# A change to a kernel

A Trainium2 kernel in raw Bass. Each change is traced through the code before it is run; then its result is given, and at the end why.

## The inputs

From the reference program:

~~~python
D_MODEL = 1024
BATCH = 1
SEQ = 256
DEPTH = 1
N_MEM = 256
GDN_HEADS = 4
GDN_DK = 128
GDN_DV = 128
GDN_CONV = 4
GDN_CHUNK = 64
DIFF_HEADS = 4
DIFF_DQK = 64
DIFF_DV = 2 * DIFF_DQK
Q_BLOCK = 128
XA_HEADS = 4
XA_DH = D_MODEL // XA_HEADS
N_EXPERTS = 32
TOP_K = 4
D_FF = D_MODEL
SWIGLU_ALPHA = 1.702
SWIGLU_LIMIT = 7.0
MOE_BLOCK = 128
LN_EPS = 1e-5
RMS_EPS = 1e-6
DEEPNORM_ALPHA = (2 * DEPTH) ** 0.25
DEEPNORM_BETA = (8 * DEPTH) ** -0.25
GDN_QK_W = GDN_HEADS * GDN_DK
GDN_V_W = GDN_HEADS * GDN_DV
DIFF_QK_W = DIFF_HEADS * 2 * DIFF_DQK
DIFF_V_W = DIFF_HEADS * DIFF_DV
MIX_WIDTH = GDN_V_W + DIFF_V_W
IN_SIZES = (GDN_QK_W, GDN_QK_W, GDN_V_W, GDN_V_W, GDN_HEADS, GDN_HEADS, DIFF_QK_W, DIFF_QK_W, DIFF_V_W)
IN_COLS = sum(IN_SIZES)
kernel_name = 'hybrid_gdn_diffattn_memxattn_moe_deepnorm'
~~~

The reference program's inputs, by name, type and shape:

~~~text
x: float32 [1, 256, 1024]
mem: float32 [1, 256, 1024]
w_in: float32 [1, 1024, 3592]
gdn_conv_w: float32 [1, 4, 1, 1536]
gdn_a_log: float32 [1, 4]
gdn_dt_bias: float32 [1, 4]
gdn_norm_w: float32 [1, 128]
diff_lq1: float32 [1, 64]
diff_lk1: float32 [1, 64]
diff_lq2: float32 [1, 64]
diff_lk2: float32 [1, 64]
diff_norm_w: float32 [1, 128]
w_out: float32 [1, 1024, 1024]
ln1_g: float32 [1, 1024]
ln1_b: float32 [1, 1024]
xa_wq: float32 [1, 1024, 1024]
xa_wk: float32 [1, 1024, 1024]
xa_wv: float32 [1, 1024, 1024]
xa_wo: float32 [1, 1024, 1024]
ln2_g: float32 [1, 1024]
ln2_b: float32 [1, 1024]
router_w: float32 [1, 1024, 32]
router_b: float32 [1, 32]
exp_w_gate: float32 [1, 32, 1024, 1024]
exp_b_gate: float32 [1, 32, 1024]
exp_w_up: float32 [1, 32, 1024, 1024]
exp_b_up: float32 [1, 32, 1024]
exp_w_down: float32 [1, 32, 1024, 1024]
exp_b_down: float32 [1, 32, 1024]
ln3_g: float32 [1, 1024]
ln3_b: float32 [1, 1024]
~~~

## The kernel

This version passes the check below. Parts that the changes do not touch are left out, as marked.

~~~python
from contextlib import ExitStack
import numpy as np
import concourse.bass as bass
from concourse import mybir
F32 = mybir.dt.float32
I32 = mybir.dt.int32
ALU = mybir.AluOpType
ACT = mybir.ActivationFunctionType
AX_X = mybir.AxisListType.X
P = 128
D_MODEL = 1024
SEQ = 256
TB = SEQ // P
KC = D_MODEL // P
HALF = D_MODEL // 2
# ... lines 16 to 30 left out
N_EXPERTS = 32
TOP_K = 4
CAP = 32
# ... lines 34 to 39 left out
K_ID, K_IOTA, K_UT, K_US, K_ONE, K_CM, K_SOLVE = 0, 128, 192, 320, 448, 576, 960
# ... lines 41 to 49 left out
    last = light.pop()
# ... lines 51 to 81 left out
def unit_table():
# ... lines 83 to 91 left out
    u += [("U0", "A"), ("U1", "A"), ("WT", "A"), ("sc2_0", "D"), ("sc2_1", "D"), ("S", "A"), ("O0", "A"), ("aT1", "A")]
# ... lines 93 to 97 left out
    u += [("xs3", "D"), ("vm2", "A"), ("bT", "A"), ("pT0", "A"), ("pT1", "A"), ("vm3", "A"), ("pT2", "A"), ("oT0", "A")]
# ... lines 99 to 104 left out
UNIT_AT = {name: i for i, (name, _) in enumerate(UNITS)}
# ... lines 106 to 113 left out
def emptied(name):
    at = UNIT_AT[name]
    engine = UNITS[at][1]
    return engine, sum(e == engine for _, e in UNITS[:at + 1])
# ... lines 118 to 124 left out
N_ATT = len(ATTENTION_LOADS)
SLOTS = 6
G0, U0, G1, U1, D0, D1 = range(6)
ROLE_INPUT = ["exp_w_gate", "exp_w_up", "exp_w_gate", "exp_w_up", "exp_w_down", "exp_w_down"]
# ... lines 129 to 134 stand in the diff
    ctx = ExitStack()
    with ctx:
        def sb(name, cols, dt=F32, rows=P):
            return ctx.enter_context(nc.sbuf_tensor(name, [rows, cols], dt))
        def sem(name):
            return ctx.enter_context(nc.semaphore(name))
# ... lines 141 to 148 stand in the diff
                     ("tail_mem", 1024),
                     ("conv_in", CONV_CHUNKS * (SEQ + PAD))]
        main = sb("main", sum(cols for _, cols in main_cols))
        region, start = {}, {}
# ... lines 153 to 168 stand in the diff
        memT = memT_mem[:, :].rearrange("p (k t) -> p k t", k=KC)
        cin = conv_in[:, :].rearrange("p (c t) -> p c t", c=CONV_CHUNKS)
        cout = conv_out[:, :].rearrange("p (c t) -> p c t", c=CONV_CHUNKS)
        qn, kn, vT = cout[:, 0:4, :], cout[:, 4:8, :], cout[:, 8:12, :]
        def pairs(mem, at, n=PAIRS):
            return mem[:, at:at + n * P].rearrange("p (g s) -> p g s", g=n)
# ... lines 175 to 177 left out
        LT, M1, AT, kbg, vbeta = pairs(lt_mem, 0), pairs(m1_mem, 0), pairs(at_mem, 0), pairs(kv_mem, 0), pairs(kv_mem, 1024)
        ktail, qd = pairs(tail_mem, 0, 4), pairs(tail_mem, 512, 4)
        gB, diff, vnew = M1, LT, pairs(lt_mem, 0, 4)
        sq_mem = kv_mem
        sq = sq_mem.rearrange("p (c t) -> p c t", c=8)
        sz3 = sz[:, :].rearrange("p (b n) -> p b n", b=TB)
        dqk3 = dqk[:, :].rearrange("p (k t) -> p k t", k=KC)
        dv3 = dv[:, :].rearrange("p (b n) -> p b n", b=TB)
        km3 = km[:, :].rearrange("p (k t) -> p k t", k=KC)
        vm3 = vm[:, :].rearrange("p (b n) -> p b n", b=TB)
        dp = [vm[:, 768 * i:768 * (i + 1)].rearrange("p (c n) -> p c n", c=2) for i in range(2)]
        aT = xT_mem[:, 0:4 * 384].rearrange("p (h n) -> p h n", h=4)
        o_flat = m1_mem
        od_sb = conv_out[:, 2048:3072]
        xp = kv_mem[:, :].rearrange("p (h b m) -> p h b m", h=4, b=TB)
        pT = mem_mem[:, :].rearrange("p (h m t) -> p h m t", h=4, m=TB)
        oT = conv_in[:, 0:2048].rearrange("p (k t) -> p k t", k=KC)
        ident = kst[:, K_ID:K_ID + P]
# ... lines 196 to 202 left out
        key_col, expert_id, minus_id = (ranks[:, c:c + 1] for c in (R_KEYCOL, R_E, R_MINUS_E))
        block_mask = ln_mem[:, S_BLOCK:S_BLOCK + 4]
        solved = ln_mem[:, S_EYE:S_EYE + 256].rearrange("p (j r) -> p j r", j=8)
        factor = conv_out[:, 0:1024].rearrange("p (r k) -> p r k", r=32)
# ... lines 207 to 213 stand in the diff
            at[0] += n
            return small[:, at[0] - n:at[0]]
        columns = take(80)
        convw = columns[:, 0:48]
# ... lines 218 to 242 left out
        filling, own_key, rank, position = (take(1)[0:N_EXPERTS, :] for _ in range(4))
# ... lines 244 to 249 left out
        assert at[0] <= 704
# ... lines 251 to 255 left out
        columns_raw = sz[0:80, 0:128]
        lam_raw = vm[:, 0:256]
        gnw = vm[:, 256:384]
        dnw = km[:, 0:128]
        w_ba = dqk[:, 0:256].rearrange("p (k n) -> p k n", k=KC)
        ba_parts = dqk[:, 256:512]
        ba_pick = dqk[:, 512:520]
# ... lines 263 to 265 left out
        keys, at_rank, through_position, at_position = (
            conv_in[0:N_EXPERTS, at:at + n] for at, n in ((704, 32), (736, 32), (768, 32), (800, 33)))
        block_steps = conv_in[0:N_EXPERTS, 840:840 + SEQ // CAP - 1]
        mg, mu = (conv_in[:, 256 * i:256 * (i + 1)].rearrange("p (j f s) -> p j f s", j=4, f=2) for i in (4, 5))
        router_w = conv_in[:, 2048:2048 + KC * N_EXPERTS]
        router_w3 = router_w.rearrange("p (k e) -> p k e", k=KC)
        biased_w3 = at_mem[:, 0:KC * N_EXPERTS].rearrange("p (k e) -> p k e", k=KC)
        router_sums = at_mem[:, 256:256 + 2 * N_EXPERTS]
        x2T = [mem.rearrange("p (k t) -> p k t", k=KC) for mem in (at_mem, m1_mem)]
        xgT = conv_in[:, 2304:2560].rearrange("p (v h u s) -> p v h u s", v=2, h=2, u=2)
        gselT = conv_in[:, 2560:2816]
        gpad = conv_in[:, 2816:3072].rearrange("p (b c e) -> p b c e", b=TB, c=2)
# ... lines 278 to 288 stand in the diff
        banks = [ctx.enter_context(nc.psum_tensor(f"bank{i}", [P, 512], F32)) for i in range(8)]
        def bank(name):
            return banks[bank_at(name)]
        acc = [[bank(f"acc{2 * b + h}") for h in range(2)] for b in range(TB)]
        gu_bank, xgT_bank = bank("xg0"), bank("xgT0")
        guT_bank = y_bank = bank("etab")
        xg_bank = gselT_bank = bank("cum")
        unit_filled = sem("unit_filled")
        act_emptied = sem("act_emptied")
# ... lines 298 to 303 stand in the diff
        ld_ident, ld_gate = sem("ld_ident"), sem("ld_gate")
        ld_const, ld_lev, ld_mem, ld_vec, ld_ba = (sem(n) for n in ("ld_const", "ld_lev", "ld_mem", "ld_vec", "ld_ba"))
        ba_zero, ba_picked = sem("ba_zero"), sem("ba_picked")
# ... lines 307 to 310 left out
        ld_rt, ld_bias, ld_bdown = sem("ld_rt"), sem("ld_bias"), sem("ld_bdown")
        ld_cols = sem("ld_cols")
        ld_rank = sem("ld_rank")
        gu0_used = sem("gu0_used")
# ... lines 315 to 348 left out
        gu_done, gu_copied = sem("gu_done"), sem("gu_copied")
# ... lines 350 to 353 left out
        last_down = [sem(f"last_down{i}") for i in range(2)]
        sum_done, mean_ready, square_done = sem("sum_done"), sem("mean_ready"), sem("square_done")
        y_done, y_copied = sem("y_done"), sem("y_copied")
# ... lines 357 to 364 left out
        def _(sp):
            for h in range(2):
                sp.dma_start(x3[:, 0, h * HALF:(h + 1) * HALF], d["x"][0, 0:P, h * HALF:(h + 1) * HALF]).then_inc(ld_x[h], 16)
            for k in range(4):
                sp.dma_start(slots[0][:, k, :], d["w_in"][0, k * P:(k + 1) * P, C_QK:C_QK + 1024])\
                    .then_inc(ring_full[0] if k == 3 else ld_first[k], 16)
            def load_needed_later():
                sp.dma_start(kst[:, K_ID + P:N_CONST], d["consts"][:, K_ID + P:N_CONST]).then_inc(ld_const, 16)
                for i, name in enumerate(["diff_lq1", "diff_lk1", "diff_lq2", "diff_lk2"]):
                    sp.dma_start(lam_raw[:, 64 * i:64 * i + 64], d[name][0:1, :].partition_broadcast(P)).then_inc(ld_vec, 16)
                for dst, name in ((gnw, "gdn_norm_w"), (dnw, "diff_norm_w")):
                    sp.dma_start(dst, d[name][0:1, :].partition_broadcast(P)).then_inc(ld_vec, 16)
                sp.dma_start(ln_mem[:, 0:N_SOLVE], d["consts"][:, K_SOLVE:K_RANK]).then_inc(ld_lev, 16)
                sp.dma_start(mem3, d["mem"][0].rearrange("(b p) n -> p b n", p=P)).then_inc(ld_mem, 16)
                sp.dma_start(rb, d["router_b"][0:1, :].partition_broadcast(P)).then_inc(ld_rt, 16)
            for i, (name, col, cols, half) in enumerate(ATTENTION_LOADS):
                if i == 0:
                    continue
                if i == SLOTS:
                    load_needed_later()
                if i >= SLOTS:
# ... lines 386 to 402 stand in the diff
            sp.wait_ge(mix_ready, 4)
            load_role(G0, 1, odd=True)
            load_first(G0)
            load_first(U0)
            sp.wait_ge(unit_filled, UNIT_AT["xs3"] + 1)
            load_role(U0, 1, odd=True)
            load_first(G1)
            load_first(U1)
            sp.wait_ge(unit_filled, UNIT_AT["oT3"] + 1)
            load_role(G1, 1, odd=True)
            load_role(U1, 1, odd=True)
            load_role(D0, 1, odd=True)
            load_first(D0)
            load_first(D1)
            sp.wait_ge(ln_ready, 5)
            load_role(D1, 1, odd=True)
            sp.wait_ge(order_ready, 1)
# ... lines 420 to 433 stand in the diff
                sp.wait_ge(gu_done, done)
                load_role(G1, e, odd)
                load_role(U1, e, odd)
                sp.wait_ge(d0_used, done)
                load_role(D0, e, odd)
                sp.wait_ge(y_done, done)
                if last:
# ... lines 441 to 451 stand in the diff
            for h in range(2):
                cols = slice(h * HALF, (h + 1) * HALF)
                sp.wait_ge(out_ready, h + 1)
                sp.dma_start(out[0, 0:P, cols], x3[:, 0, cols]).then_inc(out_stored, 16)
            sp.wait_ge(out_stored, 64)
        @block.gpsimd
        def _(pool):
            pool.memset(dqk[:, 0:256], 0.0).then_inc(ba_zero, 1)
# ... lines 460 to 474 left out
            for q in range(4):
                rows = slice(32 * q, 32 * q + 32)
                pool.drain()
                last = pool.tensor_tensor(diag[rows, :, :], ident[rows, rows].unsqueeze(1).broadcast_to([32, PAIRS, 32]),
# ... lines 479 to 490 left out
            pool.wait_ge(ld_ln, 32)
            pool.tensor_tensor(x3[:, 1, :], x3[:, 1, :], ln_g, ALU.mult)
            pool.drain()
            pool.tensor_tensor(x3[:, 1, :], x3[:, 1, :], ln_b, ALU.add).then_inc(ln_ready, 1)
            root(6, rstd_fin[0])
# ... lines 496 to 501 stand in the diff
        def _(act):
            act.dma_start(ident, d["consts"][:, K_ID:K_ID + P]).then_inc(ld_ident, 16)
            for h in range(2):
                act.dma_start(x3[:, 1, h * HALF:(h + 1) * HALF], d["x"][0, P:SEQ, h * HALF:(h + 1) * HALF]).then_inc(ld_x[2 + h], 16)
            act.dma_start(columns_raw[0:48, :], d["gdn_conv_w"][0].rearrange("t o (c p) -> (t o c) p", p=P)).then_inc(ld_cols, 16)
            for i, name in enumerate(("ln1_g", "ln1_b", "ln2_g", "ln2_b")):
# ... lines 508 to 518 left out
            def empty(name, dst, src=None, func=ACT.Copy, **kw):
                ps = filled(name)
                act.activation(dst, ps[:, :] if src is None else src(ps), func, **kw).then_inc(act_emptied, 1)
            def as3(n):
                return lambda ps: ps[:, :].rearrange("p (g s) -> p g s", g=n)
# ... lines 524 to 534 left out
            empty("qk0", cin[:, 0:2, PAD:], as3(2))
            empty("qk1", cin[:, 2:4, PAD:], as3(2))
            silu(0)
            empty("qk2", cin[:, 4:6, PAD:], as3(2))
            silu(1)
            empty("qk3", cin[:, 6:8, PAD:], as3(2))
            silu(2)
            empty("v0", cin[:, 8:10, PAD:], as3(2))
            silu(3)
            empty("v1", cin[:, 10:12, PAD:], as3(2))
            silu(4)
            empty("z0", sz3[:, 0, :], func=ACT.Silu)
            silu(5)
            empty("z1", sz3[:, 1, :], func=ACT.Silu)
            for i in range(4):
                empty(f"ss{i}", sq_mem[:, 512 * i:512 * (i + 1)], func=ACT.Ln, bias=eps_rms)
# ... lines 551 to 574 left out
            def empty_km(i):
                empty(f"km{i}", km3[:, 2 * i:2 * i + 2, :], as3(2))
            def empty_vm(i):
                empty(f"vm{i}", vm3[:, i // 2, (i % 2) * HALF:(i % 2 + 1) * HALF])
            def empty_T(name, i, dst, gains=None):
                ps = filled(f"{name}{i}")
                tok = slice((i // 2) * P, (i // 2 + 1) * P)
                if gains is None:
                    act.activation(dst[:, 4 * (i % 2):4 * (i % 2) + 4, tok], as3(4)(ps), ACT.Copy).then_inc(act_emptied, 1)
                    return
                for j in range(4):
                    k = 4 * (i % 2) + j
                    last = act.activation(dst[:, k, tok], ps[:, j * P:(j + 1) * P], ACT.Identity,
                                          scale=gains[0][:, k:k + 1], bias=gains[1][:, k:k + 1])
                last.then_inc(act_emptied, 1)
            def diff_exp(h, c):
                i = 2 * h + c
                act.wait_ge(sm_in, i + 1)
                for q, (a, b) in enumerate(((0, P), (P, 3 * P))):
# ... lines 594 to 596 left out
            def empty_aT(h):
                empty(f"aT{h}", aT[:, h, :], lambda ps: ps[:, 0:384])
            def empty_head_out(name, dst, i, b, col):
# ... lines 600 to 603 left out
                act.activation(dst, ps[:, :], ACT.Copy).then_inc(act_emptied, 1)
# ... lines 605 to 611 left out
            empty("M64", M1[64:128, :, 0:64], lambda ps: ps[64:128, :].rearrange("p (g s) -> p g s", g=PAIRS))
# ... lines 613 to 618 left out
            for g in range(TB):
                empty(f"U{g}", u_sb[:, 4 * g:4 * g + 4, :], as3(4))
            empty("WT", wT, as3(4))
            empty("S", S_sb, as3(4))
# ... lines 623 to 633 left out
            load_gains("ln1")
            empty_vm(0)
            empty_head_out("OD0", od_sb[:, 0:512], 2, 0, 512)
            empty_head_out("OD1", od_sb[:, 512:1024], 3, 1, 512)
# ... lines 638 to 645 stand in the diff
                empty_T("x1T", i, xT, (gcol1, bcol1))
            def cross_exp(h):
                act.wait_ge(xsm_in, h + 1)
                for b in range(TB):
# ... lines 650 to 652 left out
            def empty_pT(h):
                empty(f"pT{h}", pT[:, h, :, :], as3(2))
            def empty_oT(h):
                empty(f"oT{h}", oT[:, 2 * h:2 * h + 2, :], as3(2))
            empty("xq0", dqk3[:, 0:2, :], as3(2))
            empty("xq1", dqk3[:, 2:4, :], as3(2))
            cross_exp(0)
            empty("xq2", dqk3[:, 4:6, :], as3(2))
            cross_exp(1)
            empty("xq3", dqk3[:, 6:8, :], as3(2))
# ... lines 663 to 666 left out
            act.wait_ge(y_zero, 1)
            for h in range(2):
                act.dma_start(y_sb[64 * h:64 * h + N_EXPERTS, :], d["exp_b_down"][0][:, h * HALF:(h + 1) * HALF]).then_inc(ld_bdown, 16)
            act.dma_start(router_w.rearrange("p (k e) -> p k e", k=KC),
# ... lines 671 to 677 stand in the diff
            empty_pT(2)
            empty_oT(0)
            empty_oT(1)
            empty_pT(3)
            empty_oT(2)
            empty_oT(3)
            for i in (0, 2, 1):
                empty(f"x2T{i}", x2T[i // 2][:, 4 * (i % 2):4 * (i % 2) + 4, :], as3(4))
# ... lines 686 to 688 left out
            empty("xg0", xg_sb, lambda ps: ps[:, 0:256])
            empty("xgT0", xgT, lambda ps: ps[:, 0:256].rearrange("p (v h u s) -> p v h u s", v=2, h=2, u=2))
            act.wait_ge(rt_in, 1)
            act.activation(expl, expl, ACT.Exp).then_inc(rt_exp, 1)
            empty("GT", gselT, lambda ps: ps[:, 0:256])
            def block_copies(n):
                act.wait_ge(gu_done, n + 1)
                act.activation(gu_sb, gu_bank[:, :], ACT.Copy).then_inc(gu_copied, 1)
# ... lines 697 to 699 left out
                act.activation(hT, mg, ACT.Sigmoid, scale=SWIGLU_ALPHA).then_inc(sig_ready, 1)
                act.wait_ge(gselT_done, n + 2)
                act.activation(gselT, gselT_bank[:, 0:256], ACT.Copy).then_inc(gselT_ready, 1)
                act.wait_ge(y_done, n + 1)
                act.activation(y_sb, y_bank[:, :], ACT.Copy).then_inc(y_copied, 1)
            act.wait_ge(tab_ready, 1)
            last_n = last_block_number(act)
            def last_copies():
                act.wait_ge(gselT_done, last_n + 2)
                act.activation(gselT, gselT_bank[:, 0:256], ACT.Copy).then_inc(gselT_ready, 1)
                act.wait_ge(gu_done, last_n + 1)
                act.activation(gu_sb, gu_bank[:, :], ACT.Copy).then_inc(gu_copied, 1)
                act.wait_ge(mg_ready, last_n + 1)
                act.activation(hT, mg, ACT.Sigmoid, scale=SWIGLU_ALPHA).then_inc(sig_ready, 1)
                act.wait_ge(y_done, last_n + 1)
                act.activation(y_sb, y_bank[:, :], ACT.Copy).then_inc(y_copied, 1)
            block_copies(0)
            with act.Fori(1, last_n) as n:
                block_copies(n)
            last_copies()
            for h in range(2):
                act.wait_ge(scat_done, 3 + h)
                act.activation(x3[:, 1, h * HALF:(h + 1) * HALF], acc[1][h][:, :], ACT.Copy,
                               accum_out=sums_fin[:, h:h + 1]).then_inc(sum_done, 1)
            act.wait_ge(mean_ready, 1)
            for h in range(2):
                act.activation(x3[:, 1, h * HALF:(h + 1) * HALF], acc[1][h][:, :], ACT.Square, bias=offset,
                               accum_out=sums_fin[:, h:h + 1]).then_inc(square_done, 1)
            for h in range(2):
                cols = slice(h * HALF, (h + 1) * HALF)
                act.wait_ge(out_ready, h + 3)
                act.dma_start(out[0, P:SEQ, cols], x3[:, 1, cols]).then_inc(out_stored, 16)
        @block.tensor
        def _(pe):
# ... lines 734 to 736 left out
                    wait_emptied(pe, before_in_bank(name))
                return bank(name)
            def need(*names):
                for name in names:
# ... lines 741 to 747 stand in the diff
                    last = pe.transpose(ps[:, j * P:(j + 1) * P], src[:, c * P:(c + 1) * P], ident)
                last.then_inc(unit_filled, 1)
            def channel_major(name, w, chunks, src):
                ps = begin(name)
                for j, c in enumerate(chunks):
                    for k in range(KC):
                        last = pe.matmul(ps[:, j * SEQ:(j + 1) * SEQ], w(k)[:, c * P:(c + 1) * P], src[:, k, :],
                                         start=(k == 0), stop=(k == KC - 1))
                last.then_inc(unit_filled, 1)
            def token_major(name, srcT, b, w, col, parts=()):
                ps = begin(name)
                for k in range(KC):
                    if k in dict(parts):
                        need(dict(parts)[k])
                    last = pe.matmul(ps[:, :], srcT[:, k, b * P:(b + 1) * P], w(k)[:, col:col + 512],
                                     start=(k == 0), stop=(k == KC - 1))
                last.then_inc(unit_filled, 1)
            def through(*loads):
                return lambda k: slots[loads[k // 4] % SLOTS][:, k % 4, :]
            def used_up(n, after):
                pe.wait_ge(unit_filled, UNIT_AT[after] + 1)
                pe.sem_inc(ring_used, n)
            pe.wait_ge(ld_ident, 16)
            def x_T(i):
                pe.wait_ge(ld_x[i], 16)
                transpose_block(f"xT{i}", x3[:, i // 2, :], range(4 * (i % 2), 4 * (i % 2) + 4))
# ... lines 774 to 777 left out
            for k in range(KC // 2):
# ... lines 779 to 782 left out
                for i in range(4):
                    ps = begin(f"qk{i}") if k == 0 else bank(f"qk{i}")
                    pe.matmul(ps[:, 0:SEQ], w(k)[:, 2 * i * P:(2 * i + 1) * P], xT[:, k, :], start=(k == 0), stop=False)
# ... lines 786 to 790 left out
            for i in range(4):
                ps = bank(f"qk{i}")
                for k in range(KC // 2, KC):
                    pe.matmul(ps[:, 0:SEQ], w(k)[:, 2 * i * P:(2 * i + 1) * P], xT[:, k, :], start=False, stop=(k == KC - 1))
                if i == 1:
                    pe.wait_ge(ba_copied, 1)
                    pe.wait_ge(ba_picked, 1)
                    for b in range(TB):
                        last = pe.matmul(bank("ba")[:, SEQ + 8 * b:SEQ + 8 * b + 8], ba_parts[:, b * P:(b + 1) * P], ba_pick,
                                         start=True, stop=True)
                    last.then_inc(unit_filled, 2)
                for k in range(KC):
                    last = pe.matmul(ps[:, SEQ:2 * SEQ], w(k)[:, (2 * i + 1) * P:(2 * i + 2) * P], xT[:, k, :],
                                     start=(k == 0), stop=(k == KC - 1))
                last.then_inc(unit_filled, 1)
                if i == 0:
                    pe.wait_ge(ld_ba, 16)
                    ps = begin("ba")
                    for k in range(KC):
# ... lines 810 to 968 left out
            def tokens_T(name, i, src):
                transpose_block(f"{name}{i}", src[:, i // 2, :], range(4 * (i % 2), 4 * (i % 2) + 4))
# ... lines 971 to 975 left out
            for i in range(4):
                if i == 3:
                    pe.wait_ge(ln_applied, 1)
                    tokens_T("x1T", 0, x3)
                    tokens_T("x1T", 1, x3)
                b = i // 2
                token_major(f"h{i}", xT, b, through(9, 10), (i % 2) * HALF, ((0, f"mixT{2 * b}"), (4, f"mixT{2 * b + 1}")))
            def xq_part(i, b):
                w = through(13, 14)
                ps = bank(f"xq{i}")
                for j in range(2):
                    for k in range(KC):
                        last = pe.matmul(ps[:, j * SEQ + b * P:j * SEQ + (b + 1) * P], w(k)[:, (2 * i + j) * P:(2 * i + j + 1) * P],
                                         xT[:, k, b * P:(b + 1) * P], start=(k == 0), stop=(k == KC - 1))
# ... lines 990 to 1006 left out
            tokens_T("x1T", 2, x3)
            tokens_T("x1T", 3, x3)
# ... lines 1009 to 1017 left out
            cross_scores(2)
            used_up(2, "xq3")
            cross_scores(3)
# ... lines 1021 to 1029 stand in the diff
                ps = begin(f"pT{h}")
                for m in range(2):
                    for b in range(TB):
                        last = pe.transpose(ps[:, (2 * m + b) * P:(2 * m + b + 1) * P], xp[:, h, b, m * P:(m + 1) * P], ident)
                last.then_inc(unit_filled, 1)
            def cross_out(h):
# ... lines 1036 to 1039 left out
                for j in range(2):
                    for m in range(2):
                        c = 2 * h + j
                        last = pe.matmul(ps[:, j * SEQ:(j + 1) * SEQ], vm3[:, m, c * P:(c + 1) * P], pT[:, h, m, :],
# ... lines 1044 to 1050 left out
            cross_out(0)
            cross_out(1)
            probs_T(3)
            cross_out(2)
# ... lines 1055 to 1061 stand in the diff
                                     start=(k == 0), stop=(k == KC - 1))
                return last
            arrived(15)
            ps = begin("wo0")
# ... lines 1066 to 1071 left out
            tokens_T("x2T", 0, x3)
# ... lines 1073 to 1076 left out
            tokens_T("x2T", 2, x3)
# ... lines 1078 to 1080 left out
            tokens_T("x2T", 1, x3)
            wo_steps(bank_wo3, 3, range(4, 8)).then_inc(unit_filled, 1)
            def route(ps, b, steps):
                for k in steps:
                    last = pe.matmul(ps[:, 0:N_EXPERTS], x2T[b][:, k, :], router_w3[:, k, :], start=(k == 0), stop=(k == KC - 1))
                return last
            def begin_sum(i):
                pe.matmul(begin(f"acc{i}")[:, :], alpha_eye, x3[:, i // 2, (i % 2) * HALF:(i % 2 + 1) * HALF],
# ... lines 1089 to 1093 left out
            tokens_T("x2T", 3, x3)
# ... lines 1095 to 1115 left out
            def stay_busy(ps, products):
                for _ in range(products):
                    pe.matmul(ps[:, 0:P], ident, ident, start=True, stop=True)
            def gather(ps, normalised=None):
# ... lines 1120 to 1126 stand in the diff
                            last = pe.matmul(ps[at:at + CAP, 0:256], selw[:, b, :], quarters[:, h, u, :, :],
                                             start=(b == 0), stop=(b == 1))
                return last
            def gathered_T(ps):
                for v in range(2):
                    last = pe.transpose(ps[:, v * P:(v + 1) * P], xg_sb.rearrange("p (c v) -> p v c", v=2)[:, v, :], ident)
# ... lines 1133 to 1146 left out
            def gates_T():
                pe.wait_ge(route_ready, 1)
                ps = begin("GT")
                for b in range(TB):
                    last = pe.transpose(ps[:, b * P:(b + 1) * P], gpad[:, b, :, :].rearrange("p c e -> p (c e)"), ident)
# ... lines 1152 to 1157 left out
            def xg_chunk(k):
                return xgT[:, k % 2, k // 4, k % 4 // 2, :]
            def scatter(b, final=False):
                for h in range(2):
                    last = pe.matmul(acc[b][h][:, :], gselT[64 * h:64 * h + 64, b * P:(b + 1) * P],
                                     y_sb[64 * h:64 * h + 64, :], start=False, stop=final)
                    if final:
# ... lines 1165 to 1179 stand in the diff
                        last = pe.transpose(gselT_bank[:, b * P:(b + 1) * P], gsel_rows[:, b, :], ident)
                    last.then_inc(gselT_done, 1)
                def gate_up(k):
# ... lines 1183 to 1190 stand in the diff
                for k in range(4):
                    last = gate_up(k)
                    if first and k == 0:
                        block_counts()
                last.then_inc(gu0_used, 1)
                if first:
                    block_table()
                if last_block:
# ... lines 1199 to 1204 left out
                arrived(G1)
                arrived(U1)
                for k in range(4, KC):
                    last = gate_up(k)
                last.then_inc(gu_done, 1)
                if first:
# ... lines 1211 to 1214 left out
                    pe.sem_inc(gselT_done, 1)
                    pe.wait_ge(ld_bdown, 32)
                if not last_block:
# ... lines 1218 to 1222 left out
                for j in range(4):
                    last = pe.transpose(guT_bank[:, j * P:(j + 1) * P], gu_sb.rearrange("p (c j) -> p j c", j=4)[:, j, :], ident)
                last.then_inc(guT_done, 1)
                if last_block:
# ... lines 1227 to 1232 left out
                def down(f, role):
                    arrived(role)
                    for pair in range(2):
                        if last_block and role == D1:
                            pe.wait_ge(last_down[pair], 16)
# ... lines 1238 to 1244 stand in the diff
                down(0, D0).then_inc(d0_used, 1)
                if not last_block:
                    next_gates()
                down(1, D1).then_inc(y_done, 1)
            need("xgT0")
            work(0, 0, odd=False, first=True)
            pe.wait_ge(tab_ready, 1)
            last_n = last_block_number(pe)
            with pe.Fori(1, last_n) as n:
                p = pe.value_load(itab[0:1, bass.ds(n + T_P, 1)], min_val=0, max_val=N_EXPERTS - 1)
                parity = pe.to_reg(p % 2)
                pe.wait_ge(xgT_ready, n)
                with pe.If_eq(parity, 0):
                    work(n, p, odd=False)
                with pe.If_ne(parity, 0):
                    work(n, p, odd=True)
            pe.wait_ge(xgT_ready, last_n)
            work(last_n, N_EXPERTS - 1, odd=True, last_block=True)
# ... lines 1263 to 1267 left out
        def _(dve):
# ... lines 1269 to 1272 left out
            def as3(ps, n):
                return ps[:, :].rearrange("p (g s) -> p g s", g=n)
            dve.wait_ge(ld_ident, 16)
            dve.reduce_sum(ba_pick, ident.rearrange("p (c n) -> p n c", c=4)[:, 0:8, :], AX_X).then_inc(ba_picked, 1)
            for i in (0, 2, 1, 3):
                dve.tensor_copy(xT[:, 4 * (i % 2):4 * (i % 2) + 4, (i // 2) * P:(i // 2 + 1) * P], as3(filled(f"xT{i}"), 4)).then_inc(dve_emptied, 1)
            dve.wait_ge(ba_parted, 1)
            dve.tensor_copy(ba_parts, bank("ba")[:, 0:SEQ]).then_inc(ba_copied, 1)
            ps = filled("ba")
            dve.tensor_copy(ba, ps[:, SEQ:SEQ + 16]).then_inc(dve_emptied, 1)
# ... lines 1283 to 1305 left out
            dve.sem_inc(gate_step, 1)
# ... lines 1307 to 1328 left out
            dve.sem_inc(lam_in, 1)
# ... lines 1330 to 1332 left out
            dve.sem_inc(gate_step, 1)
# ... lines 1334 to 1341 left out
            dve.sem_inc(dec_in, 1)
# ... lines 1343 to 1361 left out
            for g in range(TB):
# ... lines 1363 to 1367 left out
                dve.sem_inc(dve_emptied, 1)
                dve.sem_inc(lmat_ready, 1)
            dve.wait_ge(dec_ready, 2)
            for g in range(TB):
                tt(AT[:, 4 * g:4 * g + 4, :], as3(filled(f"KQ{g}"), 4), DT[:, 4 * g:4 * g + 4, :], ALU.mult).then_inc(dve_emptied, 1)
# ... lines 1373 to 1375 left out
            tt(kbg[:, 4:8, :], as3(filled("ktok1"), 4), row_b(begs[:, 4:8], 4, P), ALU.mult).then_inc(dve_emptied, 1)
# ... lines 1377 to 1431 left out
            dve.sem_inc(dve_emptied, 1)
# ... lines 1433 to 1457 left out
            wait_emptied(dve, "U1")
            tt(vnew, u_sb[:, 4:8, :], ps, ALU.subtract).then_inc(vnew_ready, 1)
            dve.drain()
            dve.sem_inc(dve_emptied, 1)
# ... lines 1462 to 1499 left out
            for b in range(TB):
                dve.tensor_copy(xT[:, 4:8, b * P:(b + 1) * P], as3(filled(f"mixT{2 * b + 1}"), 4)).then_inc(dve_emptied, 1)
            for b in range(TB):
# ... lines 1503 to 1505 left out
                if b == 0:
# ... lines 1507 to 1511 left out
                    tt(x3[:, 0, :], x3[:, 0, :], ln_b, ALU.add).then_inc(ln_ready, 1)
            empty_T("x1T3", (gcol1, bcol1))
            def cross_probs(h):
                dve.wait_ge(xsm_exp, 2 * h + 2)
                dve.sem_inc(dve_emptied, 1)
# ... lines 1517 to 1528 left out
            ts(alpha_eye, ident, ALPHA, None, ALU.mult).then_inc(alpha_ready, 1)
# ... lines 1530 to 1537 left out
            dve.sem_inc(rsum_ready, 1)
# ... lines 1539 to 1542 left out
            dve.sem_inc(dve_emptied, 1)
# ... lines 1544 to 1570 left out
            stt(x3[:, 0, :], x3[:, 0, :], rstd_fin[0], ln_b, ALU.mult, ALU.add).then_inc(ln_ready, 1)
# ... lines 1572 to 1577 left out
            def finish_half(h):
                cols = slice(h * HALF, (h + 1) * HALF)
                stt(x3[:, 1, cols], x3[:, 1, cols], rstd_fin[1], ln_b[:, cols], ALU.mult, ALU.add).then_inc(ln_ready, 1)
# ... lines 1581 to 1603 left out
            ts(filling, counts_ps[0:32, 64:65], 1.0 / CAP, None, ALU.mult)
            dve.drain()
            dve.sem_inc(dve_emptied, 1)
            ts(keys, keys, own_key, None, ALU.is_gt)
            ts(block_steps, iota[0:32, 1:SEQ // CAP], filling, None, ALU.is_lt)
# ... lines 1609 to 1616 left out
            dve.reduce_sum(position, at_rank, AX_X)
            dve.drain()
            ts(through_position, iota[0:32, 0:32], position, None, ALU.is_ge)
            dve.drain()
            dve.sem_inc(cnt_ready, 1)
# ... lines 1622 to 1624 left out
            dve.sem_inc(rt_in, 1)
            ps = filled("cum")
            dve.tensor_copy(cumc[0:32, :], ps[0:32, 0:2])
            dve.tensor_copy(itab[0:1, T_CUM:T_CUM + 2 * N_EXPERTS], ps[0:1, 32:96])
            ts(itab[0:1, T_LAST:T_LAST + 1], ps[0:1, 63:64], 1.0, None, ALU.subtract)
            dve.drain()
            dve.sem_inc(dve_emptied, 1)
            dve.sem_inc(order_ready, 1)
# ... lines 1633 to 1636 left out
            dve.tensor_copy(itab[0:1, T_P:T_P + 2 * TABLE], erow)
            dve.drain()
            dve.sem_inc(tab_ready, 1)
# ... lines 1640 to 1657 left out
            def block_vectors(n, e, last_block=False):
                if not last_block:
                    e_next = dve.value_load(itab[0:1, bass.ds(n + (T_E + 1), 1)], min_val=0, max_val=N_EXPERTS - 1)
                dve.drain()
                dve.wait_ge(gselT_done, n + 1)
                for b in range(TB):
                    last = ts(gsel[:, b, :, :], tile_b(selw[:, b, :], 4, CAP), G2[:, b, bass.ds(e, 1)], None, ALU.mult)
                last.then_inc(gsel_ready, 1)
# ... lines 1666 to 1672 stand in the diff
                    return tt(dst, gT[:, :, w, :, :], b.unsqueeze(3).broadcast_to([P, 4, 2, CAP]), ALU.add)
                dve.wait_ge(guT_done, n + 1)
                biased(mg, 0)
                dve.drain()
# ... lines 1677 to 1684 left out
                tt(hT, mu, hT, ALU.mult).then_inc(hT_ready, 1)
                if not last_block:
# ... lines 1687 to 1689 left out
            with dve.Fori(1, last_n) as n:
                e = dve.value_load(itab[0:1, bass.ds(n + T_E, 1)], min_val=0, max_val=N_EXPERTS - 1)
                block_vectors(n, e)
            e = dve.value_load(itab[0:1, bass.ds(last_n + T_E, 1)], min_val=0, max_val=N_EXPERTS - 1)
            block_vectors(last_n, e, last_block=True)
            def halves(b, h):
                return x3[:, b, h * HALF:(h + 1) * HALF], ln3_g[:, h * HALF:(h + 1) * HALF], ln3_b[:, h * HALF:(h + 1) * HALF]
# ... lines 1697 to 1714 left out
            ts(offset, offset, -1.0 / D_MODEL, None, ALU.mult).then_inc(mean_ready, 1)
# ... lines 1716 to 1723 left out
            ts(rstd_fin[1], rstd_fin[1], 1.0 / D_MODEL, LN_EPS, ALU.mult, ALU.add).then_inc(var_in, 1)
# ... lines 1725 to 1730 left out
_INS = ['x', 'mem', 'w_in', 'gdn_conv_w', 'gdn_a_log', 'gdn_dt_bias', 'gdn_norm_w', 'diff_lq1', 'diff_lk1', 'diff_lq2',
        'diff_lk2', 'diff_norm_w', 'w_out', 'ln1_g', 'ln1_b', 'xa_wq', 'xa_wk', 'xa_wv', 'xa_wo', 'ln2_g', 'ln2_b',
        'router_w', 'router_b', 'exp_w_gate', 'exp_b_gate', 'exp_w_up', 'exp_b_up', 'exp_w_down', 'exp_b_down',
# ... lines 1734 to 1752 left out
~~~

## The check

Each version is built for the chip and then run in the instruction-level simulator with its race detector on. The run must end, and the outputs must be finite and agree with the reference within bounds. A version can fail by a data race, a semaphore race, a deadlock, NaN or inf, wrong values, a read of memory that it has not written, or a refusal by the build. The simulator fills memory that was never written with NaN and refuses most reads of bytes that still belong to an earlier tile. The race detector takes semaphore waits and drains, with what follows from them, as order. Queue order serves between TensorE's matmuls and transposes, except in the row-tile case below; on another engine it does not order a compute instruction's write after an earlier compute instruction's read, whatever the distance. It also counts as data races, when nothing orders them, two engines on one PSUM bank and 32-partition quadrant, reads included; two matmuls from different row tiles of one tiling mode into one bank and quadrant; and two Pool instructions in which different Q7 cores both read or both write the same 16 partitions, the cores being counted from each operand's start partition. A wait on an engine's compute instruction covers its earlier compute instructions. Most reads of SBUF or PSUM bytes last written under another tensor's name are refused, padding included.

## Change 1, to the kernel above

~~~diff
--- before.py
+++ after.py
@@ -129,6 +129,12 @@
 ROLE_FOLLOWS = [13, 14, 11, 12, 15, 16]
 ROLE_RELEASES = [13, 13, 15, 15, 16, 17]
 ROLE_SLOT = [i % SLOTS for i in ROLE_FOLLOWS]
+GATE, UP, DOWN = range(3)
+PAIR_ROLES = [(G0, G1), (U0, U1), (D0, D1)]
+PAIR_OF = [GATE, UP, GATE, UP, DOWN, DOWN]
+SLOT_AT = [0] * SLOTS
+for _place, _role in enumerate(role for pair in PAIR_ROLES for role in pair):
+    SLOT_AT[ROLE_SLOT[_role]] = _place
 SLOT_COLS = 4 * D_MODEL
 ROLE_EARLIER = [sum(i % SLOTS == s for i in range(N_ATT)) for s in ROLE_SLOT]
 def trunk_kernel(nc, d, out):
@@ -141,8 +147,8 @@
         main_cols = [("ring", SLOTS * SLOT_COLS),
                      ("conv_out", CONV_CHUNKS * SEQ), ("sz", TB * 512),
                      ("memT_mem", KC * SEQ), ("mem_mem", TB * D_MODEL),
+                     ("dqk", KC * SEQ), ("dv", TB * 512), ("lt_mem", 1024),
                      ("km", KC * SEQ), ("vm", TB * D_MODEL),
-                     ("dqk", KC * SEQ), ("dv", TB * 512), ("lt_mem", 1024),
                      ("kv_mem", 2048), ("xT_mem", KC * SEQ),
                      ("ln_mem", 2 * D_MODEL), ("m1_mem", 1024), ("at_mem", 1024),
                      ("x_sb", TB * D_MODEL),
@@ -153,16 +159,17 @@
         for name, cols in main_cols:
             start[name] = sum(region[n].shape[1] for n in region)
             region[name] = main[:, start[name]:start[name] + cols]
-        (ring, conv_out, sz, memT_mem, mem_mem, km, vm, dqk, dv, lt_mem, kv_mem, xT_mem, ln_mem, m1_mem, at_mem, x_sb,
+        (ring, conv_out, sz, memT_mem, mem_mem, dqk, dv, lt_mem, km, vm, kv_mem, xT_mem, ln_mem, m1_mem, at_mem, x_sb,
          tail_mem, conv_in) = (region[n] for n, _ in main_cols)
         odd_slot = {G0: start["conv_out"], U0: start["dqk"], G1: start["memT_mem"], U1: start["km"],
                     D0: start["kv_mem"], D1: start["ln_mem"]}
         def weights_at(role, odd):
-            return odd_slot[role] if odd else ROLE_SLOT[role] * SLOT_COLS
+            return odd_slot[role] if odd else SLOT_AT[ROLE_SLOT[role]] * SLOT_COLS
         kst = sb("kst", N_CONST)
         small = sb("small", 704)
         itab = sb("itab", 2 * TABLE + 2 * N_EXPERTS + 1, I32)
-        slots = [ring[:, s * 4096:(s + 1) * 4096].rearrange("p (k n) -> p k n", k=4) for s in range(SLOTS)]
+        slot_mem = [ring[:, SLOT_AT[s] * SLOT_COLS:(SLOT_AT[s] + 1) * SLOT_COLS] for s in range(SLOTS)]
+        slots = [mem.rearrange("p (k n) -> p k n", k=4) for mem in slot_mem]
         x3 = x_sb[:, :].rearrange("p (b n) -> p b n", b=TB)
         xT = xT_mem[:, :].rearrange("p (k t) -> p k t", k=KC)
         mem3 = mem_mem[:, :].rearrange("p (b n) -> p b n", b=TB)
@@ -207,7 +214,7 @@
         products = conv_out[:, 1024:1280]
         diag, diag_X, diag_XT = (conv_out[:, 256 * i:256 * (i + 1)].rearrange("p (g c) -> p g c", g=PAIRS) for i in (5, 6, 7))
         ln_g, ln_b = ln_mem[:, 0:D_MODEL], ln_mem[:, D_MODEL:2 * D_MODEL]
-        ln3_at = ROLE_SLOT[G0] * SLOT_COLS
+        ln3_at = weights_at(G0, False)
         ln3_g, ln3_b = ring[:, ln3_at:ln3_at + D_MODEL], ring[:, ln3_at + D_MODEL:ln3_at + 2 * D_MODEL]
         at = [0]
         def take(n):
@@ -278,11 +285,11 @@
         gsel = conv_in[:, 2816:3072].rearrange("p (b c s) -> p b c s", b=TB, c=4)
         gsel_rows = conv_in[:, 2816:3072].rearrange("p (b s) -> p b s", b=TB)
         y_sb = tail_mem[:, 0:512]
-        ebias = tail_mem[:, 512:1024].rearrange("p (w n) -> p w n", w=2)
+        ebias = tail_mem[:, 512:1024]
         hT = kst[:, K_UT:K_UT + 256].rearrange("p (j f s) -> p j f s", j=4, f=2)
         selw = kst[:, K_CM + P:K_CM + P + TB * CAP].rearrange("p (b s) -> p b s", b=TB)
         alpha_eye = kst[:, K_CM:K_CM + P]
-        bias_raw = m1_mem[0:2 * N_EXPERTS, :].rearrange("p (w c j) -> p w j c", w=2, j=4)
+        bias_raw = m1_mem[0:2 * N_EXPERTS, :].rearrange("p (c j) -> p j c", j=KC)
         T_P, T_E, T_CUM, T_ORDER, T_LAST = 0, TABLE, 2 * TABLE, 2 * TABLE + N_EXPERTS, 2 * TABLE + 2 * N_EXPERTS
         def last_block_number(eng):
             return eng.value_load(itab[0:1, T_LAST:T_LAST + 1], min_val=N_EXPERTS - 1, max_val=MAX_BLOCKS - 1)
@@ -298,6 +305,8 @@
         dve_emptied = sem("dve_emptied")
         ring_full = [sem(f"ring_full{s}") for s in range(SLOTS)]
         odd_full = [sem(f"odd_full{role}") for role in range(6)]
+        even_pair = [sem(f"even_pair{i}") for i in range(3)]
+        odd_pair = {i: sem(f"odd_pair{i}") for i in (UP, DOWN)}
         ring_used = sem("ring_used")
         ld_x = [sem(f"ld_x{i}") for i in range(4)]
         ld_first = [sem(f"ld_first{k}") for k in range(3)]
@@ -386,17 +395,22 @@
                     sp.wait_ge(ring_used, i - SLOTS + 1)
                 src = d[name][0, :, col:col + cols].rearrange("(k p) n -> p k n", p=P)
                 if half is None:
-                    dst = ring[:, (i % SLOTS) * 4096:(i % SLOTS + 1) * 4096].rearrange("p (k n) -> p k n", k=KC)
+                    dst = slot_mem[i % SLOTS].rearrange("p (k n) -> p k n", k=KC)
                 else:
                     dst, src = slots[i % SLOTS], src[:, 4 * half:4 * half + 4, :]
                 sp.dma_start(dst, src).then_inc(ring_full[i % SLOTS], 16)
             def load_role(role, e, odd):
-                w = d[ROLE_INPUT[role]][0].rearrange("e (h p j) n -> e h p (j n)", h=2, j=4)
+                w = d[ROLE_INPUT[role]][0].rearrange("e (p h j) n -> e h p (j n)", h=2, j=4)
                 h = (0, 0, 1, 1, 0, 1)[role]
                 at = weights_at(role, odd)
                 dst = main[:, at:at + SLOT_COLS]
                 src = w[bass.ds(e, 1), h, :, :].rearrange("e p n -> p (e n)")
                 sp.dma_start(dst, src).then_inc(odd_full[role] if odd else ring_full[ROLE_SLOT[role]], 16)
+            def load_pair(pair, e, odd):
+                w = d[ROLE_INPUT[PAIR_ROLES[pair][0]]][0].rearrange("e (p j) n -> e p (j n)", j=KC)
+                at = weights_at(PAIR_ROLES[pair][0], odd)
+                src = w[bass.ds(e, 1), :, :].rearrange("e p n -> p (e n)")
+                sp.dma_start(main[:, at:at + 2 * SLOT_COLS], src).then_inc(odd_pair[pair] if odd else even_pair[pair], 16)
             def load_first(role):
                 sp.wait_ge(ring_used, ROLE_RELEASES[role])
                 load_role(role, 0, odd=False)
@@ -420,14 +434,34 @@
             def blocks_through(p, ahead=0):
                 return sp.value_load(itab[0:1, bass.ds(p + (T_CUM + ahead), 1)], min_val=1, max_val=MAX_BLOCKS)
             def load_last_down(e):
-                w = d["exp_w_down"][0].rearrange("e (h p i j) n -> e h p i (j n)", h=2, i=2, j=2)
+                w = d["exp_w_down"][0].rearrange("e (p h i j) n -> e h p i (j n)", h=2, i=2, j=2)
                 at = weights_at(D1, True)
                 for i in range(2):
                     cols = slice(at + i * SLOT_COLS // 2, at + (i + 1) * SLOT_COLS // 2)
                     sp.dma_start(main[:, cols], w[bass.ds(e, 1), 1, :, i, :].rearrange("e p n -> p (e n)")).then_inc(last_down[i], 16)
-            def load_expert(p, ahead, odd, last=False):
+            def expert_at(p, ahead):
+                return sp.value_load(itab[0:1, bass.ds(p + (T_ORDER + ahead), 1)], min_val=0, max_val=N_EXPERTS - 1)
+            def load_even(p, ahead):
                 done = blocks_through(p, ahead - 2)
-                e = sp.value_load(itab[0:1, bass.ds(p + (T_ORDER + ahead), 1)], min_val=0, max_val=N_EXPERTS - 1)
+                e = expert_at(p, ahead)
+                sp.wait_ge(gu_done, done)
+                load_pair(GATE, e, odd=False)
+                load_pair(UP, e, odd=False)
+                sp.wait_ge(y_done, done)
+                load_pair(DOWN, e, odd=False)
+            def load_odd(p, ahead):
+                done = blocks_through(p, ahead - 2)
+                e = expert_at(p, ahead)
+                sp.wait_ge(gu0_used, done)
+                load_role(G0, e, odd=True)
+                sp.wait_ge(gu_done, done)
+                load_pair(UP, e, odd=True)
+                load_role(G1, e, odd=True)
+                sp.wait_ge(y_done, done)
+                load_pair(DOWN, e, odd=True)
+            def load_halves(p, ahead, odd, last=False):
+                done = blocks_through(p, ahead - 2)
+                e = expert_at(p, ahead)
                 sp.wait_ge(gu0_used, done)
                 load_role(G0, e, odd)
                 load_role(U0, e, odd)
@@ -441,11 +475,13 @@
                     load_last_down(e)
                 else:
                     load_role(D1, e, odd)
-            with sp.Fori(0, N_EXPERTS // 2 - 2) as pair:
-                load_expert(pair * 2, 2, odd=False)
-                load_expert(pair * 2, 3, odd=True)
-            load_expert(N_EXPERTS - 4, 2, odd=False)
-            load_expert(N_EXPERTS - 4, 3, odd=True, last=True)
+            load_halves(0, 2, odd=False)
+            load_odd(0, 3)
+            with sp.Fori(0, N_EXPERTS // 2 - 3) as pair:
+                load_even(pair * 2, 4)
+                load_odd(pair * 2, 5)
+            load_even(N_EXPERTS - 4, 2)
+            load_halves(N_EXPERTS - 4, 3, odd=True, last=True)
             sp.wait_ge(gu0_used, blocks_through(N_EXPERTS - 2))
             sp.dma_start(ln3_g, d["ln3_g"][0:1, :].partition_broadcast(P)).then_inc(ld_ln, 16)
             sp.dma_start(ln3_b, d["ln3_b"][0:1, :].partition_broadcast(P)).then_inc(ld_ln, 16)
@@ -496,6 +532,26 @@
             root(7, rstd_fin[1])
             pool.sem_inc(y_copied, 1)
             pool.sem_inc(gselT_ready, 1)
+            def pass_on(pair, position):
+                for role in PAIR_ROLES[pair]:
+                    if position % 2 == 0:
+                        pool.wait_ge(ring_full[ROLE_SLOT[role]], 16 * (ROLE_EARLIER[role] + 1 + position // 2))
+                    elif position == N_EXPERTS - 1 and role == D1:
+                        for i in range(2):
+                            pool.wait_ge(last_down[i], 16)
+                    else:
+                        pool.wait_ge(odd_full[role], 16 if position == 1 else 32)
+                pool.sem_inc(odd_pair[pair] if position % 2 else even_pair[pair], 16)
+            pass_on(GATE, 0)
+            pass_on(UP, 0)
+            pass_on(DOWN, 0)
+            pass_on(UP, 1)
+            pass_on(DOWN, 1)
+            pass_on(GATE, 2)
+            pass_on(UP, 2)
+            pass_on(DOWN, 2)
+            pass_on(UP, N_EXPERTS - 1)
+            pass_on(DOWN, N_EXPERTS - 1)
             root(8, rstd_fin[0])
             root(9, rstd_fin[1])
         @block.scalar
@@ -638,8 +694,7 @@
             empty_vm(1)
             act.wait_ge(mix_ready, 2)
             for w, n in enumerate(["exp_b_gate", "exp_b_up"]):
-                act.dma_start(m1_mem[0:2 * N_EXPERTS, HALF * w:HALF * (w + 1)],
-                              d[n][0].rearrange("e (f c) -> (e f) c", f=2)).then_inc(ld_bias, 16)
+                act.dma_start(m1_mem[N_EXPERTS * w:N_EXPERTS * (w + 1), :], d[n][0]).then_inc(ld_bias, 16)
             empty_T("mixT", 0, xT)
             empty_T("mixT", 2, xT)
             for i in range(3):
@@ -671,7 +726,7 @@
                           d["router_w"][0].rearrange("(k p) e -> p k e", p=P)).then_inc(ld_rt, 16)
             act.dma_start(ranks, d["consts"][0:N_EXPERTS, K_RANK:K_END]).then_inc(ld_rank, 16)
             empty_vm(2)
-            empty("bT", ebias, as3(2))
+            empty("bT", ebias)
             empty_pT(0)
             empty_pT(1)
             empty_vm(3)
@@ -741,7 +796,7 @@
                     wait_emptied(pe, name)
             def arrived(i):
                 pe.wait_ge(ring_full[i % SLOTS], 16 * (i // SLOTS + 1))
-            dv_w = ring[:, 0:4096].rearrange("p (k n) -> p k n", k=KC)
+            dv_w = slot_mem[6 % SLOTS].rearrange("p (k n) -> p k n", k=KC)
             def transpose_block(name, src, chunks):
                 ps = begin(name)
                 for j, c in enumerate(chunks):
@@ -1021,9 +1076,8 @@
             vm_unit(2)
             pe.wait_ge(ld_bias, 32)
             ps = begin("bT")
-            for w in range(2):
-                for j in range(4):
-                    last = pe.transpose(ps[:, (4 * w + j) * 64:(4 * w + j + 1) * 64], bias_raw[:, w, j, :], ident[0:64, 0:64])
+            for j in range(KC):
+                last = pe.transpose(ps[:, j * 64:(j + 1) * 64], bias_raw[:, j, :], ident[0:64, 0:64])
             last.then_inc(unit_filled, 1)
             def probs_T(h):
                 pe.wait_ge(xp_ready, h + 1)
@@ -1055,7 +1109,7 @@
             cross_out(3)
             pe.wait_ge(rsum_ready, 1)
             pe.matmul(begin("rw")[:, 0:2 * N_EXPERTS], ones, router_sums, start=True, stop=True).then_inc(unit_filled, 1)
-            wo_w = [slots[i % SLOTS].rearrange("p k n -> p (k n)").rearrange("p (k n) -> p k n", k=KC) for i in (15, 16)]
+            wo_w = [slot_mem[i % SLOTS].rearrange("p (k n) -> p k n", k=KC) for i in (15, 16)]
             def wo_steps(ps, i, steps):
                 for k in steps:
                     last = pe.matmul(ps[:, :], oT[:, k, (i // 2) * P:(i // 2 + 1) * P], wo_w[i % 2][:, k, :],
@@ -1120,7 +1174,7 @@
                 for b in range(TB):
                     if b == 1 and normalised:
                         pe.wait_ge(ln_ready, normalised)
-                    quarters = x3[:, b, :].rearrange("p (h c u v) -> p h u c v", h=2, u=2, v=2)
+                    quarters = x3[:, b, :].rearrange("p (c h u v) -> p h u c v", h=2, u=2, v=2)
                     for h in range(2):
                         for u in range(2):
                             at = 64 * h + CAP * u
@@ -1165,15 +1219,23 @@
                         last.then_inc(scat_done, 1)
             def work(n, p, odd, first=False, last_block=False):
                 def arrived(role):
-                    if last_block and role == D1:
-                        return
-                    if odd:
+                    if first:
+                        pe.wait_ge(ring_full[ROLE_SLOT[role]], 16 * (ROLE_EARLIER[role] + 1))
+                    elif last_block:
+                        if role in (G0, G1):
+                            pe.wait_ge(odd_full[role], 8 * N_EXPERTS)
+                        elif role != D1:
+                            pe.wait_ge(odd_full[role], 32)
+                    elif odd and role in (G0, G1):
                         pe.wait_ge(odd_full[role], p * 8 + 8)
-                    else:
-                        pe.wait_ge(ring_full[ROLE_SLOT[role]], p * 8 + 16 * (ROLE_EARLIER[role] + 1))
-                def weights(role, k, half):
-                    at = weights_at(role, odd) + (k % 4) * D_MODEL + half * HALF
-                    return main[:, at:at + HALF]
+                    elif role in (G0, U0, D0):
+                        if odd:
+                            pe.wait_ge(odd_pair[PAIR_OF[role]], p * 8 + 8)
+                        else:
+                            pe.wait_ge(even_pair[PAIR_OF[role]], p * 8 + 16)
+                def row(role, j):
+                    at = weights_at(role, odd) + j * D_MODEL
+                    return main[:, at:at + D_MODEL]
                 def next_gates():
                     pe.wait_ge(gsel_ready, n + 1)
                     for b in range(TB):
@@ -1183,8 +1245,8 @@
                     for side, role in ((0, (G0, G1)[k // 4]), (1, (U0, U1)[k // 4])):
                         for f in range(2):
                             at = 64 * side + CAP * f
-                            last = pe.matmul(gu_bank[at:at + CAP, :], xg_chunk(k), weights(role, k, f),
-                                             start=(k == 0), stop=(k == KC - 1))
+                            hidden = row(role, k % 4).rearrange("p (c g j) -> p g c j", g=2, j=4)[:, f, :, :]
+                            last = pe.matmul(gu_bank[at:at + CAP, :], xg_chunk(k), hidden, start=(k == 0), stop=(k == KC - 1))
                     return last
                 arrived(G0)
                 arrived(U0)
@@ -1238,7 +1300,7 @@
                         for h in range(2):
                             for odd_j in range(2):
                                 at, j = 64 * h + CAP * odd_j, 2 * pair + odd_j
-                                last = pe.matmul(y_bank[at:at + CAP, :], hT[:, j, f, :], weights(role, j, h),
+                                last = pe.matmul(y_bank[at:at + CAP, :], hT[:, j, f, :], row(role, j)[:, h * HALF:(h + 1) * HALF],
                                                  start=(f == 0 and pair == 0), stop=(f == 1 and pair == 1))
                     return last
                 pe.wait_ge(hT_ready, n + 1)
@@ -1666,7 +1728,7 @@
                 dve.drain()
                 if not last_block:
                     select(e_next)
-                bias4 = [ebias[:, w, :].rearrange("p (j e f) -> p e f j", j=4, f=2) for w in range(2)]
+                bias4 = [ebias.rearrange("p (f j w e) -> p w e f j", f=2, j=4, w=2)[:, w, :, :, :] for w in range(2)]
                 gT = guT_bank[:, :].rearrange("p (j g f s) -> p j g f s", j=4, g=2, f=2)
                 def biased(dst, w):
                     b = bias4[w][:, bass.ds(e, 1), :, :].rearrange("p e f j -> p j (e f)")
~~~

### Trace

1. Hunks, in order.
- Header: `SLOT_AT` permutes ring slots, with pair tables.
- `main_cols`: dqk, dv, lt_mem move ahead of km, vm.
- `weights_at`, `slot_mem`, `slots`, `ln3_at`, `dv_w`, `wo_w`: ring addresses go through `SLOT_AT`.
- `ebias`, `bias_raw`, bias DMAs, "bT" transposes, `bias4`: new bias layout.
- Semaphores `even_pair` (3) and `odd_pair` (2).
- SP: row split becomes `(p h j)`; `load_pair`, `load_even`, `load_odd`, `load_halves`; new loop bounds.
- Pool: ten `pass_on` calls of waits and increments by 16.
- PE: `quarters`, `arrived`, `row`, `hidden`, `down` operand.

2. Ring placement. `ROLE_SLOT` = [13,14,11,12,15,16] mod 6 = [1,2,5,0,3,4]. Roles run in the order G0,G1,U0,U1,D0,D1, so slot 1→0, 5→1, 2→2, 0→3, 3→4, 4→5. That is a permutation, with each pair adjacent: GATE at columns 0..8191, UP at 8192, DOWN at 16384. Attention slots are addressed through `slot_mem` with the same slot numbers, so `ring_used` releases keep their meaning. `dv_w` is slot 0 and is loaded as `slot_mem[i % SLOTS]` at i=6. Left-out lines that index `ring` directly cannot be checked.

3. Odd pairs. U0 starts at dqk: 2048+1024+1024 = 4096, ending where km begins. U1 is km+vm = 4096. D0 is kv_mem+xT_mem = 4096, then ln_mem+m1_mem+at_mem = 4096. So 8192 columns from U0 or D0 cover exactly both roles. The odd GATE halves are loaded singly. Each role covers the same named regions, so the early odd loads have the same owners to wait for. The total is unchanged.

4. Does the input dimension still match? `quarters` uses d = 8c+4h+2u+v. Weights by `(p h j)` use row 8p+4h+j. `xg_chunk(k)` has v=k%2, h=k//4, u=(k%4)//2, so j=2u+v=k%4. For k=5: h=1, j=1, row 8p+5, in G1 at offset 1·1024. `load_pair` with `(p j)`, j=8, puts row 8p+5 at offset 5·1024, which is G1's offset 1·1024. Both loads agree.

5. Hidden dimension. `hidden` takes columns 8c+4f+j into flat position (c j). The `gu_sb` transpose by `"p (c j) -> p j c"` gives partition c, block j, column (side,f,s). `down(f, role)` multiplies `hT[:, j, f, :]` by row 8p+4f+j, the down row split. `load_last_down` uses 8p+4h+2i+j with h=1; piece i holds j=2i, 2i+1, which matches `j = 2 * pair + odd_j`. Output columns are still halves by h.

Operand shape: `hidden` is [128,128,4] against a 512-column output. The passing `gather` likewise gives [128,128,2] to 256 columns. Output is one bank, legal by the Trainium skill's PSUM page.

6. Biases. DMAs put gate in m1 rows 0..31 and up in 32..63, each [32,1024], with `ld_bias` at 32 in total. Transpose j reads columns 8c+j and writes [128,64] at 64j; eight of them fill 512 columns. `empty("bT", ebias)` copies all 512. Viewed as `(f j w e)`, the column is 256f+64j+32w+e and the hidden unit is 8c+4f+j, in agreement with step 5.

Can `"p e f j -> p j (e f)"` merge e (step 1, count 1) with f (step 256)? The DMA source's `"e p n -> p (e n)"` merges a count-1 e of step 1048576 with n, which is not contiguous merging either. So the builder drops a count-1 dimension, and the result steps f by 256.

7. Coverage of positions. `load_halves(0,2)` takes position 2 and `load_odd(0,3)` 3. `Fori(0,13)` with pair*2 = 0..24 takes 4..28 even and 5..29 odd. `load_even(28,2)` takes 30, and the last halves 31. Positions 0 and 1 are the early loads. Every one is covered once. `blocks_through(p, ahead-2)` gives position q-2 each time.

8. Even counts. `ring_full` reaches 16(E+1) at position 0 and 16(E+2) at position 2. `pass_on` waits for 16(E+1+position//2), the same. `even_pair`: Pool 16 at 0, Pool 32 at 2, DMA 48 at 4. PE waits p·8+16: 16, 32, 48, and 256 at 30.

Odd counts: `odd_pair` is 16 by Pool at 1, 32 by DMA at 3, 240 at 29, 256 by Pool at 31. PE waits p·8+8: 16, 32, 240, 256. G0 and G1 count every odd position on `odd_full`, so the final is 256 = 8·32. U0, U1, D0 have 16 at 1 and 32 at 31, as the last block and `pass_on` wait. D1 at 31 goes through `last_down`.

9. Do any weights lack a wait? In the first block `arrived` takes `ring_full` for all six roles. In the loop G0/U0/D0 wait for the pair, whose full 16 covers both halves; odd G1 waits for its own count. A repeated block of position 0 waits for 16 on `even_pair`, which follows both halves' `ring_full` through Pool. A non-final block of 31 finds 256 after `pass_on` waited for both `last_down`. The final block waits directly.

10. Can mixed increments confuse a wait? DMA for position 4 on GATE follows `gu_done` through position 2, and PE reached that only after waiting for 32, so both Pool increments precede it. DOWN 4 follows `y_done`, after PE's DOWN wait. Odd 3 likewise follows PE's wait for 16. Pool's increment for 31 follows `odd_full` 32, whose DMA followed blocks of 29, whose PE wait was 240. The DMA page's warning on two in-flight DMAs sharing a semaphore therefore does not apply: the uses are serial.

With only one block at position 0, PE bypasses Pool, and position 2 may raise `ring_full` to 16(E+2) before Pool looks for 16(E+1). The lower level was complete before position 2 was issued, since PE had waited for it, so that wait has one meaning.

11. Overwrites. `load_even` writes both GATE and UP after `gu_done` and DOWN after `y_done`: all reads of q-2 are over. `load_odd` writes only G0 after `gu0_used`, then UP and G1 after `gu_done`. Position 31's halves write U0 after `gu0_used`, while U1 of 29 is still read at separate columns; the pair DMA of 29 had landed. `ln3_at` is 0, G0's even place, written after `gu0_used` through position 30, whose reads PE made after `even_pair` 256.

12. Deadlock? Pool's order is 0's pairs, 1's, 2's, 31's. Position 2's loads need position 0's blocks, which need only the earlier three passes. Position 1 needs passes four and five, placed before GATE 2. Pool then waits for 31 while PE runs on DMA increments, and `root(8)`, needed only after the final sums, follows. The `y_copied` and `gselT_ready` credits are given before `pass_on`. No cycle appears.

13. Remaining limits. Five semaphores are added against the 256 on the core, of which some are reserved; the total is partly in left-out lines. The 32 KiB run per partition gives 128 long rows, far from the descriptor limit. Pool's increment by 16 is a plain sequencer addition; the Trainium skill does not say it is refused on a DMA's semaphore.

14. Weighing. No fault was followed to failure. The riskiest new access is PE's unguarded read of the second half of a pair, closed by the pair wait at the first half, with `pass_on` waiting on both halves. The remaining doubt is a left-out ring index or a builder rule on mixed increments. The forecast is a pass.

Verdict before the run: it passes the check (chance of passing: 83 in 100).

### Result

The version passed the check. It also gave the right result on a Trainium2 chip.

## Why change 1 passed

A near version deadlocked:

~~~text
DeadlockException: Deadlock detected!
simulate(): machine quiescent with 43 timeline(s) still parked — deadlock:
  core 0 I-151: parked on SemWait { wait: SyncWait { sync_type: semaphore, id: 202, ant_name: Some("d0_used"), wait_mode: sem_ge_reg, wait_value: None, wait_reg: Some("SP_tmp_load_itab_118") }, receive_overhead_ns: 0 }
  core 0 I-1930: parked on SemWait { wait: SyncWait { sync_type: semaphore, id: 198, ant_name: Some("gselT_ready"), wait_mode: sem_ge_imm, wait_value: Some(1), wait_reg: None }, receive_overhead_ns: 29 }
[cut]
~~~

From that version to this one:

~~~diff
--- before.py
+++ after.py
@@ -531,4 +531,6 @@
             root(6, rstd_fin[0])
             root(7, rstd_fin[1])
+            pool.sem_inc(y_copied, 1)
+            pool.sem_inc(gselT_ready, 1)
             def pass_on(pair, position):
                 for role in PAIR_ROLES[pair]:
@@ -551,6 +553,4 @@
             pass_on(UP, N_EXPERTS - 1)
             pass_on(DOWN, N_EXPERTS - 1)
-            pool.sem_inc(y_copied, 1)
-            pool.sem_inc(gselT_ready, 1)
             root(8, rstd_fin[0])
             root(9, rstd_fin[1])
~~~

The easiest break is Pool's in-order stream. `pass_on(DOWN, 2)` waits for the position 2 load of D0 on `ring_full`. SP issues that load in `load_halves(0, 2, odd=False)` only after `sp.wait_ge(d0_used, done)`, and PE increments `d0_used` in `down(0, D0).then_inc(d0_used, 1)`. So nothing that PE needs for position 0's blocks may stand behind that pass. `pool.sem_inc(y_copied, 1)` and `pool.sem_inc(gselT_ready, 1)` are such credits, and here they precede every `pass_on`.

The near version gave them after `pass_on(DOWN, N_EXPERTS - 1)`. Its message shows I-151 parked on `d0_used`, with the register `SP_tmp_load_itab_118`, and I-1930 parked on `gselT_ready` at 1. Likely these are SP in `load_halves(0, 2, odd=False)` and PE in the first block, with Pool parked at `pass_on(DOWN, 2)`; the register's name points to SP, but the message as cut names neither PE nor Pool's instruction. The waits on the two credits are in left-out lines.

The rule comes from code and message: an increment behind a wait in one stream cannot serve work on which that wait depends. The passes themselves stay sound: each waits for both halves before adding 16, and later pair loads follow PE's use of that count. The version also gave the right result on a chip.

The trace in hindsight. The forecast was right. Step 12 decided it, with "credits are given before `pass_on`", but stated the placement without tracing what it prevents. One phrase there holds of the passes alone: position 0's blocks "need only the earlier three passes", but they also need Pool's credits. Repeated blocks need those passes, the first takes `ring_full` directly, and the near run stopped with a wait for `gselT_ready` at 1, a Pool credit. The recounted numbers hold: 256 for `odd_pair` at 31, 32 for `odd_full[U0]`, five new semaphores. Step 6 guessed that the builder drops a count-1 dimension; step 13 left Pool's increment by 16 and the semaphore total open. The pass settles that this build accepts them. Step 2's left-out ring indices caused no failure. Step 9 is wrong in one detail: in odd blocks G0, like G1, waits on its own `odd_full`, as step 8 says, and not on a pair.

To carry over. When waits are added to an engine's in-order stream, list every increment that follows them there and check that no awaited load or block depends on one of those increments.
